# A change to a kernel

A Trainium2 kernel in raw Bass. Each change is traced through the code before it is run; then its result is given, and at the end why.

## The inputs

From the reference program:

~~~python
D_MODEL = 1024
BATCH = 1
SEQ = 256
DEPTH = 2
CTX_LEN = 256
GRID_W = 64
MLA_HEADS = 8
MLA_NOPE = 64
MLA_ROPE = 32
MLA_V = 64
MLA_QK = MLA_NOPE + MLA_ROPE
Q_LORA = 768
KV_LORA = 256
NA_HEADS = 8
NA_DIM = 64
NA_KH = 8
NA_KW = 16
D_FF = 4 * D_MODEL
N_BRANCH = 2
ROPE_BASE = 10000.0
ROPE_PAIRS = MLA_ROPE // 4
EPS = 1e-6
Q_BLOCK = 128
OFF_CQ = N_BRANCH * D_MODEL
OFF_CKV = OFF_CQ + Q_LORA
OFF_KR = OFF_CKV + KV_LORA
OFF_NA = OFF_KR + MLA_ROPE
IN_COLS = OFF_NA + 3 * NA_HEADS * NA_DIM
N_MIXERS = 4
F32 = jnp.float32
ML_HEADS = 4
ML_DK = 256
ML_DV = 512
ML_QK = ML_HEADS * ML_DK
ML_INNER = ML_HEADS * ML_DV
ML_CHUNK = 64
ML_SPLITS = (ML_QK, 2 * ML_QK, 2 * ML_QK + ML_INNER, 2 * ML_QK + 2 * ML_INNER, 2 * ML_QK + 3 * ML_INNER)
ML_PROJ = 2 * ML_QK + 3 * ML_INNER + 4 * ML_HEADS
AT_HEADS = 16
AT_KV_HEADS = 4
AT_GROUP = AT_HEADS // AT_KV_HEADS
AT_HEAD_DIM = 64
AT_WINDOW = 128
AT_BLOCK = 128
AT_Q = AT_HEADS * AT_HEAD_DIM
AT_KV = AT_KV_HEADS * AT_HEAD_DIM
def setup_inputs(seed=0):
    out = dict(first_inputs(seed))
    for name, value in second_inputs(seed + 1).items():
        if name != "x":
            out[name + "_2"] = value
    return out
def setup_inputs(seed=0):
    import zlib
    import numpy as np
    out = dict(_drawn_inputs(seed))
    spreads = {}
    factors = {'g_attn': 3.339,
     'g_qa': 8.0,
     'g_kva': 3.419,
     'g_mla_q': 8.0,
     'g_mla_k': 8.0,
     'g_na_q': 8.0,
     'g_na_k': 8.0,
     'rpb': 8.0,
     'ctx_2': 3.052,
     'ada_b_2': 8.0,
     'norm_g_2': 8.0,
     'ml_head_g_2': 8.0,
     'at_q_g_2': 8.0,
     'at_k_g_2': 8.0,
     'at_sink_2': 8.0}
    for name, (base, spread) in spreads.items():
        noise = np.random.default_rng([zlib.crc32(name.encode()), seed]).standard_normal(out[name].shape)
        drawn = base * np.exp(spread * noise) if base else spread * noise
        out[name] = __import__('jax').numpy.asarray(drawn.astype(out[name].dtype))
    for name, factor in factors.items():
        out[name] = (out[name] * factor).astype(out[name].dtype)
    return out
~~~

## The kernel

This version passes the check below. Parts that the changes do not touch are left out, as marked.

~~~python
from contextlib import ExitStack
import numpy as np
import concourse.bass as bass
from concourse import mybir
F32 = mybir.dt.float32
F32R = mybir.dt.float32r
ALU = mybir.AluOpType
ACT = mybir.ActivationFunctionType
AX = mybir.AxisListType
D = 1024
CTX = 256
LAT = 256
T = CTX + LAT
# ... lines 14 to 22 left out
    at = 0
# ... lines 24 to 59 left out
        at = slice(j0 - c + NA_KW - 1, j0 - c + 2 * NA_KW - 1)
# ... lines 61 to 82 left out
PARTS = {"c": (0, CTX, 1), "l": (CTX, T, 0)}
# ... lines 84 to 89 left out
        self.key, self.src, self.nk, self.n, self.i, self.slot = key, src, nk, n, i, i % NRAW
# ... lines 91 to 98 left out
        return self.key in POOL_PANELS
# ... lines 100 to 110 left out
    def cols(key, w, k0, nk, n0, n1, first=0):
        for a, at in enumerate(range(n0, n1, 256)):
# ... lines 113 to 169 left out
class Done:
    def __init__(self):
        self.at, self.counting = {}, True
    def up(self, signal, *names):
        signal.n += 1
        self.mark(signal, *names)
        return signal.sem, 1
    def mark(self, signal, *names):
        for x in names:
            self.at[x] = (signal.sem, signal.n)
# ... lines 180 to 191 left out
        self.psum, self.done, self.of, self.turn, self.held = psum, done, {}, 0, set()
# ... lines 193 to 195 left out
    def take(self, key, among=range(6), hold=False):
# ... lines 197 to 212 left out
def program(nc, d, out):
    with ExitStack() as ctx:
# ... lines 215 to 222 left out
        pe, ve, se, po = (Signal(sem(n)) for n in ("tensor_done", "vector_done", "scalar_done", "pool_done"))
        done = Done()
        up, mark = done.up, done.mark
# ... lines 226 to 248 left out
        with ExitStack() as mix:
# ... lines 250 to 256 left out
            with ExitStack() as st:
# ... lines 258 to 262 left out
                msums, mrms = sb([128, 2, 4, 8], F32, st), sb([128, 2, 4, 8], F32, st)
                mscr = sb([128, 4, 8], F32, st)
                gcol = sb([128, 2, 2], F32, st)
                mtabs = sb([128, 2, 4, 2, 2, 8], F32, st)
                nss = {n: sb([128, 3, 4, 8], F32, st) for n in "qk"}
                gq8 = sb([128, 1], F32, st)
# ... lines 269 to 279 left out
            nT = {"q": xT[:, 0:4, :], "k": xT[:, 4:8, :]}
            def ntok(n, tile, c0=0, c1=4):
                return nT[n][:, c0:c1, tile * 128:tile * 128 + 128]
# ... lines 283 to 303 left out
        with ExitStack() as mix:
# ... lines 305 to 308 left out
            with ExitStack() as st:
                vd = sb([128, 4, 4, 64], F32, st)
                qk = sb([128, 4, 4, 64], F32, st)
# ... lines 312 to 324 left out
        def S(n):
            return small[:, SMALL[n][0]:SMALL[n][1]]
        ident = C("ident")
        kept = nc.dram_tensor("x_between", (128, 8, LAT), F32, kind="Internal").ap()
        psum = ctx.enter_context(nc.psum_tensor(name("ps"), [128, 8, 512], F32))
        banks = Banks(psum, done)
        items = plan()
        at = {p.key: p for p in items}
        def kinds(c0, c1):
            return [(a, b, t) for a, b, t in ((0, CTX, 1), (CTX, T, 0)) if a < c1 and b > c0]
# ... lines 335 to 341 left out
        def head_units(l, kind, qT, kT, vt, base, y, bias_of=None, rms=None):
            units = []
            for q0 in (CTX,) if l else (CTX, 0) if kind == "M" else (0, CTX):
                for p in range(4):
                    at_ = [base(2 * p + g) for g in range(2)]
                    for xs in ((0,), (1,)) if q0 else ((0, 1),):
                        r = slice(q0 + xs[0] * 128, q0 + xs[-1] * 128 + 128)
                        tiles = slice(q0 // 128 + xs[0], q0 // 128 + xs[-1] + 1)
# ... lines 350 to 417 left out
        def tensor(e):
            banks.start()
            def bank(key, among=range(6), hold=False):
                had = banks.take(key, among, hold)
                if had is not None:
                    e.wait_ge(*done(("read", had)))
                return banks(key)
# ... lines 425 to 527 left out
            def softmax(s, units, PT, beside=None):
                n_u = len(units)
                for i in range(n_u + 3):
                    if i < n_u:
                        u = units[i]
                        par = i % 2
                        o = [bank(("s", s, i, g), (2 * par + g,)) for g in range(2)]
# ... lines 535 to 541 left out
                        if u["mask"]:
                            a, b, m = u["mask"]
                            for g in range(2):
                                t = e.matmul(o[g][:, a:b], ident, m, start=False, stop=True)
                        t.then_inc(*up(pe, ("full", ("s", s, i))))
                    if beside:
                        beside(i)
                    if 2 <= i < n_u + 2:
# ... lines 550 to 552 left out
                        for g in range(2):
                            o = bank(("pT", s, i2, g), (4 + g,))
                            if g == 0:
                                e.wait_ge(*done(("p", s, i2)))
                            for k in range(n):
                                for x in range(xs):
                                    t = e.transpose(o[:, (k * xs + x) * 128:(k * xs + x) * 128 + 128],
                                                    work[:, 2 * par + g, (x * n + k) * 128:(x * n + k) * 128 + 128], ident)
                        t.then_inc(*up(pe, ("full", ("pT", s, i2))))
                    if i >= 3:
# ... lines 563 to 565 left out
                        o = bank(("o", s, i3), (6 + par,))
# ... lines 567 to 574 left out
            def first_layer(l):
                last = l == 1
                q0 = CTX if last else 0
                tiles = [2, 3] if last else [0, 1, 2, 3]
# ... lines 579 to 582 left out
                for kind in ("ckv", "cq") if last else ("cq", "ckv"):
                    c0 = q0 if kind == "cq" else 0
# ... lines 585 to 599 left out
                o = bank(("lsums", l), (6,))
                e.wait_ge(*done(("sq+", "cq", l)))
                e.wait_ge(*done(("sq+", "ckv", l)))
                for x in range(2):
                    for tile in range(4) if x else tiles:
                        c = tile * 128 - (0 if x else q0)
                        t = e.matmul(o[:, 4 * x + tile:4 * x + tile + 1], work[:, 2 + x, c:c + 128], ones[:, 0:1], start=True, stop=True)
                t.then_inc(*up(pe, ("full", ("lsums", l))))
                for n, a in (("q", 0), ("q", 1), ("k", 0), ("k", 1)):
                    p = at["na", l, 2 * "qk".index(n) + a]
                    weights(p)
                    for tile in tiles if n == "q" else range(4):
                        tokens_left(("na", l, n, a, tile), p, 0, 256, xa, tile)
                    used(p)
                    if n == "q" and a == 0:
                        o = bank(("krT", l))
                        e.wait_ge(*done(("kr out", l)))
                        for tile in range(4):
                            t = e.transpose(o[:, tile * 32:tile * 32 + 32], utmp[1][0:32, tile * 128:tile * 128 + 128], ident[0:32, 0:32])
                        t.then_inc(*up(pe, ("full", ("krT", l))))
                for a in range(3):
                    p = at["uq", l, a]
                    weights(p)
                    for tile in tiles:
                        tokens_left(("uq", l, a, tile), p, 0, 256, lambda k: (cqh[:, k, :], cql[:, k, :]), tile,
                                    (lambda k: ("cqlo", l, k)) if a == 0 and tile == tiles[0] else None)
                    used(p)
                p = at["ukv", l, 0]
                weights(p)
                for tile in range(4):
                    for hf in range(2):
# ... lines 631 to 644 stand in the diff
                        weights(p)
                    tokens_left(("na", l, "v", a, tile), p, 0, 256, xa, tile, None, among)
                    if tile == 3:
# ... lines 648 to 653 stand in the diff
                        if h == 0:
                            e.wait_ge(*done(("q rope", l, tile)))
                        t = e.transpose(o[0:96, x * 128:x * 128 + 128], qtok[:, tile, h * 96:h * 96 + 96], ident)
                    t.then_inc(*up(pe, ("full", ("qT", l, h))))
                for h in range(8):
                    o = bank(("kT", l, h))
                    for tile in range(4):
                        if h == 0:
                            e.wait_ge(*done(("k normed", l, tile)))
                        t = e.transpose(o[0:96, tile * 128:tile * 128 + 128], ktok[:, tile, h, :], ident)
                    t.then_inc(*up(pe, ("full", ("kT", l, h))))
                mark(pe, ("mla feats", l))
                units = mla_units(l) + na_units(l)
                n_m = len(units) // 2
                def beside(i):
                    if i < 2:
                        for x in range(2):
                            values(1, 2 * i + x, (4 + 2 * i + x,))
                    if i == n_m - 1:
                        mark(pe, ("m scores", l))
                    if i == 2 * n_m - 1:
                        mark(pe, ("n scores", l))
                    if 0 <= i - 2 * n_m < 2:
                        p = at["gm", l, 0]
                        if i == 2 * n_m:
                            weights(p)
                        weight_left(("gm", l, 0, i - 2 * n_m), i - 2 * n_m, p, xa, q0, None, T, range(4))
                softmax(f"MN{l}", units, mPT, beside)
                used(at["gm", l, 0])
                for h in range(4):
                    for kind in ("gm", "gn", "mo", "no"):
# ... lines 685 to 688 left out
                        for j in range(2):
                            if kind in ("gm", "gn"):
                                weight_left((kind, l, h, j), j, p, xa, q0)
                            elif kind == "mo":
                                weight_left((kind, l, h, j), j, p, lambda k: (Mh[:, k, :], Ml[:, k, :]), q0,
                                            (lambda k: ("y", "M", l)) if h == 0 and j == 0 else None)
                            else:
                                weight_left((kind, l, h, j), j, p, lambda k: (Nh[:, k, :], Nl[:, k, :]), q0,
# ... lines 697 to 699 left out
                for a in range(3):
                    p = at["wo", l, a]
                    weights(p)
                    for j in range(2):
                        weight_left(("wo", l, 2 * a + j), j, p, lambda k: (gYh[:, k, :], gYl[:, k, :]), q0,
                                    (lambda k: ("ylo", l, k)) if a == 0 and j == 0 else None)
                    used(p)
                turn(s, at["wo", l, 3], ("wo", l), lambda k: (gYh[:, k, :], gYl[:, k, :]), parts, q0, vectors=2)
                if last:
# ... lines 709 to 711 left out
                    mark(pe, ("xa free", "s0", "c"))
                n = 0
                for kind, g in MLP_ORDER:
                    hh, hl = H[g % 2]
                    for a in range(4):
                        p = at[f"ff{kind}", l, 4 * g + a]
                        if kind == 2 and g == 3 and a == 3:
                            turn("s0" if last else "n1.1", p, ("ff2", l, g), lambda k: (hh[:, k, :], hl[:, k, :]), parts, q0, (1, 4))
# ... lines 720 to 724 left out
                        else:
                            for j in range(2):
                                if kind == 1:
                                    weight_left(keys[j], j, p, xa, q0)
                                else:
                                    weight_left(keys[j], j, p, lambda k: (hh[:, k, :], hl[:, k, :]), q0,
# ... lines 731 to 737 left out
                    if kind == 2:
                        mark(pe, ("ff2 end", l, g))
            def lstm_layer():
                s = "s0"
                for kind in ("mq", "mk"):
                    for a in range(4):
# ... lines 744 to 752 left out
                        if kind == "mk" and a == 0:
                            o = bank(("gsum",))
# ... lines 755 to 803 left out
                for i in range(19):
                    if i < 16:
# ... lines 806 to 808 left out
                        if i == 0:
                            e.wait_ge(*done("lstm qk"))
# ... lines 811 to 813 left out
                        t.then_inc(*up(pe, ("full", ("qk", i))))
# ... lines 815 to 874 left out
            def attention_layer():
                s = "s1"
                for n in range(2):
# ... lines 878 to 880 left out
                    for x in "cl":
                        tiles = [t for t in range(4) if PARTS[x][0] <= t * 128 < PARTS[x][1]]
# ... lines 883 to 895 left out
                                    t.then_inc(*up(pe, ("full", ("atkv", n, tile))))
# ... lines 897 to 955 left out
        def scalar(e):
# ... lines 957 to 970 left out
            def begin(p):
                hi_to(next_weight(p))
            def ada_out(i):
                r = i // 4
                if i % 4 == 3:
# ... lines 976 to 978 left out
                    e.activation(arow[r % 2][:, :], banks(("ada", r))[:, 0:256], ACT.Copy).then_inc(*up(se, ("row", r), ("read", ("ada", r))))
            def beside(p):
                for i in WITH.get(p.key, []):
                    ada_out(i)
# ... lines 983 to 994 left out
            def rms(s, x):
# ... lines 996 to 998 left out
                if x == "c" or s == "n2.1":
                    own()
                    e.activation(root[:, :], epst[:, :], ACT.Sqrt).then_inc(*up(se))
                e.wait_ge(*done(("full", key)))
                e.activation(rst[:, a:b], banks(key)[:, a:b], ACT.Sqrt, scale=1.0 / D, bias=epst[:, 0:1]).then_inc(
# ... lines 1004 to 1035 left out
            def out(key, o, i, func=ACT.Copy, *names, scale=1.0):
                e.wait_ge(*done(("full", key)))
                e.activation(o, i, func, scale=scale).then_inc(*up(se, ("read", key), *names))
            def softmax(s, units, PT, st, beside):
                nm, rs = st[0], st[1]
                n_u, spot = len(units), spots(units)
                for i in range(n_u + 3):
# ... lines 1043 to 1073 left out
                    beside(i)
# ... lines 1075 to 1077 left out
            def first_layer(l):
                last = l == 1
                q0 = CTX if last else 0
                nq = T - q0
                tiles = [2, 3] if last else [0, 1, 2, 3]
# ... lines 1083 to 1090 left out
                for x, kind in enumerate(("ckv", "cq") if last else ("cq", "ckv")):
                    h, gain, c0, acc, n_p = (cqh, S(f"gqa{l}"), q0, 2, 3) if kind == "cq" else (ckh, S(f"gkva{l}"), 0, 3, 1)
                    for a in range(n_p):
                        begin(at[kind, l, a])
                        for j in range(2):
# ... lines 1096 to 1099 left out
                            if x and c < 2:
                                first = "ckv" if last else "cq"
                                e.wait_ge(*done(("sq+", first, l)))
# ... lines 1103 to 1110 left out
                for x, n_c in enumerate((6, 2)):
                    r = slice(0 if x else tiles[0], 4)
                    e.activation(lrms[:, x, r], banks(key)[:, 4 * x + r.start:4 * x + 4], ACT.Sqrt, scale=1.0 / (128 * n_c),
                                 bias=epst[:, 0:1]).then_inc(*up(se, ("lrt", l), ("read", key)))
# ... lines 1115 to 1118 left out
                def values(a, tile):
                    key = ("na", l, "v", a, tile)
                    out(key, nvt[:, tile, a * 256:a * 256 + 256], banks(key)[:, 0:256], ACT.Copy, ("Nv", l))
                for n, a in (("q", 0), ("q", 1), ("k", 0), ("k", 1)):
                    tl = tiles if n == "q" else [0, 1, 2, 3]
                    p = at["na", l, 2 * "qk".index(n) + a]
                    begin(p)
                    for tile in tl:
                        key = ("na", l, n, a, tile)
                        out(key, ntok(n, tile, 2 * a, 2 * a + 2), banks(key)[:, 0:256].rearrange("p (c t) -> p c t", c=2))
                    beside(p)
# ... lines 1130 to 1132 left out
                    if a == 1:
# ... lines 1134 to 1137 left out
                        for tile in tl:
                            e.activation(work[:, tile, :].rearrange("p (c t) -> p c t", c=4), ntok(n, tile), ACT.Square).then_inc(
                                *up(se, ("nsq", l, n, tile)))
                    if n == "k" and a == 0:
                        r = slice(tiles[0], 4)
                        e.wait_ge(*done(("ns", l, "q")))
                        e.activation(nss["q"][:, 1, r], nss["q"][:, 0, r], ACT.Sqrt).then_inc(*up(se, ("nrt", l, "q")))
                for a in range(3):
                    if a:
                        begin(at["uq", l, a])
                    for tile in tiles:
                        key = ("uq", l, a, tile)
                        if a == 0 and tile == tiles[0]:
                            e.wait_ge(*done(("lrms", l)))
                        out(key, qtok[:, tile, a * 256:a * 256 + 256], banks(key)[:, 0:256], ACT.Copy, scale=lrms[:, 0, tile:tile + 1])
                    if a == 0:
                        e.wait_ge(*done(("ns", l, "k")))
                        e.activation(nss["k"][:, 1], nss["k"][:, 0], ACT.Sqrt).then_inc(*up(se, ("nrt", l, "k")))
# ... lines 1156 to 1158 left out
                e.wait_ge(*done(("nsum", l, "k", 3)))
                own()
                for x, tile in enumerate(tiles):
                    if x >= 2:
                        e.wait_ge(*done(("hsum", l, "q", tile - 2)))
                    e.activation(sq[tile % 2], qtok[:, tile].rearrange("p (h e) -> p h e", e=96), ACT.Square).then_inc(
                        *up(se, ("hsq", l, "q", tile)))
                for tile in range(4):
                    for hf in range(2):
                        key = ("ukv", l, tile, hf)
                        o = banks(key).rearrange("p (h e) -> p h e", e=128)
                        e.wait_ge(*done(("full", key)))
                        r = lrms[:, 1, tile:tile + 1]
                        e.activation(ktok[:, tile, hf * 4:hf * 4 + 4, 0:64], o[:, :, 0:64], ACT.Copy, scale=r).then_inc(
                            *up(se, ("k out", l, tile, hf)))
                    e.wait_ge(*done(("hsum", l, "q", tiles[-2 + tile % 2]) if tile < 2 else ("hsum", l, "k", tile - 2)))
# ... lines 1175 to 1194 stand in the diff
                        key = (n + "T", l, h)
                        e.wait_ge(*done(("full", key)))
                        if h == 0:
                            e.wait_ge(*done(("gcol", l)))
                        for a, b, m in kinds(first, T):
                            e.activation(dst[:, h, a:b], banks(key)[0:96, a - first:b - first], ACT.Copy,
                                         scale=gcol[0:96, 0 if n == "q" else 1, 1 - m:2 - m]).then_inc(*up(se, ("read", key)))
                mark(se, ("MT act", l))
                e.wait_ge(*done(("mla feats", l)))
                e.dma_start(bias[0].rearrange("p h i j -> p (h i j)"), d["window"][l, 0]).then_inc(s_bias[0], 16)
                begin(at["na", l, 5])
                units = mla_units(l) + na_units(l)
                def among_units(i):
                    if i < 2:
                        for x in range(2):
                            values(1, 2 * i + x)
# ... lines 1211 to 1219 left out
                for h in range(4):
                    for kind, sg in (("gm", utmp), ("gn", utmp2)):
# ... lines 1222 to 1228 left out
                        beside(at[kind, l, h])
# ... lines 1230 to 1236 left out
                    for j in range(2):
                        c = 2 * h + j
                        e.wait_ge(*done(("ymix", l, c)))
                        e.activation(gYh[:, c, q0:T], utmp2[j][:, 0:nq], ACT.Copy).then_inc(*up(se, ("yhi", l, c)))
                    beside(at["mo", l, h])
                    beside(at["no", l, h])
# ... lines 1243 to 1249 left out
                beside(at["wo", l, 3])
# ... lines 1251 to 1253 left out
                for kind, g in MLP_ORDER:
                    for a in range(4):
                        begin(at[f"ff{kind}", l, 4 * g + a])
                        if kind == 2 and g == 3 and a == 3:
# ... lines 1258 to 1261 left out
                            beside(at["ff2", l, 15])
                            continue
                        for j in range(2):
                            c = 2 * a + j
                            key = (f"ff{kind}", l, g, c)
                            if kind == 1:
                                if m >= 2:
                                    e.wait_ge(*done(("hsq", l, m - 2)))
                                out(key, utmp[m % 2][:, q0:T], banks(key)[:, 0:nq], ACT.Relu, ("relu", l, m))
# ... lines 1271 to 1273 left out
                                e.activation(H[g % 2][0][:, c, q0:T], utmp2[m % 2][:, q0:T], ACT.Copy).then_inc(*up(se, ("hhi", l, m)))
# ... lines 1275 to 1277 left out
                        beside(at[f"ff{kind}", l, 4 * g + a])
# ... lines 1279 to 1288 left out
            def lstm_layer():
                s = "s0"
                turned(s, "cl")
                for kind, dst, sc_ in (("mq", lqT, 0.0625), ("mk", lkT, 1.0)):
# ... lines 1293 to 1387 left out
            def attention_layer():
# ... lines 1389 to 1394 left out
                for tile in range(4):
                    e.activation(work[:, tile, 0:256].rearrange("p (h e) -> p h e", e=64), qk[:, tile], ACT.Square).then_inc(
# ... lines 1397 to 1399 left out
                e.activation(ass_[:, 1], ass_[:, 0], ACT.Sqrt).then_inc(*up(se, "akrt"))
# ... lines 1401 to 1403 left out
                def query_root(half):
                    r = slice(half * 8, half * 8 + 8)
                    e.wait_ge(*done(("aqs", half)))
                    e.activation(arms[:, :, r], asums[:, :, r], ACT.Sqrt).then_inc(*up(se, ("aqrt", half)))
# ... lines 1408 to 1464 left out
        def vector(e):
            nxt, rows, taken = [0], [0], [AT_START]
            def own():
                e.wait_ge(ve.sem, ve.n)
            def tt(o, a, b, op, *names):
                e.tensor_tensor(o, a, b, op).then_inc(*up(ve, *names))
            def ts(o, a, s1_, s2_, o1, o2, *names):
                if s2_ is None:
                    e.tensor_scalar(o, a, s1_, None, o1).then_inc(*up(ve, *names))
                else:
                    e.tensor_scalar(o, a, s1_, s2_, o1, o2).then_inc(*up(ve, *names))
            def stt(o, a, s_, b, o1, o2, *names):
                e.scalar_tensor_tensor(o, a, s_, b, o1, o2).then_inc(*up(ve, *names))
            def lo_to(i):
                while nxt[0] <= min(i, len(items) - 1):
                    p = items[nxt[0]]
                    for a in range(2):
                        if not p.whole and not p.on_pool():
                            e.wait_ge(*done(("hi", p.i, a)))
                            e.tensor_tensor(p.half(wlo[p.buf], a), p.half(raw[p.slot], a), p.half(whi[p.buf], a).bitcast(F32),
                                            ALU.subtract).then_inc(*up(ve, ("lo", p.i, a)))
                    nxt[0] += 1
            def begin(p):
                lo_to(next_weight(p))
# ... lines 1489 to 1497 left out
            def beside(p):
                for i in WITH.get(p.key, []):
                    if i % 4 == 0:
                        rows_out()
                    taken[0] = i + 1
# ... lines 1503 to 1516 left out
            def rms(s, x):
                a, b, _ = PARTS[x]
                e.wait_ge(*done(("rt", s, x)))
                e.reciprocal(rst[:, a:b], rst[:, a:b]).then_inc(*up(ve))
# ... lines 1521 to 1558 left out
            def rsqrt_fine(r, s_, a, dim, sums_ready, root):
                own()
                ts(s_, s_, 1.0 / dim, EPS, ALU.mult, ALU.add, sums_ready)
                e.wait_ge(*done(root))
                e.reciprocal(r, r).then_inc(*up(ve))
                own()
                tt(a, r, r, ALU.mult)
                own()
                tt(a, a, s_, ALU.mult)
                own()
                ts(a, a, -0.5, 1.5, ALU.mult, ALU.add)
                own()
                tt(r, r, a, ALU.mult)
                own()
# ... lines 1573 to 1583 left out
            def softmax(s, units, st, beside):
                nm, rs = st[0], st[1]
                n_u, spot = len(units), spots(units)
                for i in range(n_u + 4):
                    if i < n_u:
# ... lines 1589 to 1593 left out
                        if u["bias"]:
                            e.wait_ge(*u["bready"])
                            near = st[2][:, spot[i]]
                            for g in range(2):
                                v = banks(("s", s, i, g))[:, 256:512]
                                e.tensor_tensor_reduce(v, v, u["bias"][g], 1.0, NEG, ALU.add, ALU.max, near[:, g:g + 1]).then_inc(*up(ve))
                            e.tensor_reduce(mv, both[:, :, 0:256].rearrange("p g (x n) -> p g x n", x=1), AX.X, ALU.max,
                                            negate=True).then_inc(*up(ve))
# ... lines 1602 to 1614 left out
                    if 1 <= i <= n_u:
# ... lines 1616 to 1621 left out
                        e.reciprocal(r, r).then_inc(*up(ve))
# ... lines 1623 to 1640 left out
                    beside(i)
# ... lines 1642 to 1644 left out
            def first_layer(l):
                last = l == 1
                q0 = CTX if last else 0
                nq = T - q0
                tiles = [2, 3] if last else [0, 1, 2, 3]
# ... lines 1650 to 1656 left out
                ts(gcol[:, 0], S(f"gmqc{l}"), 96 ** -0.5, None, ALU.mult, None)
                e.tensor_copy(gcol[:, 1], S(f"gmkc{l}")).then_inc(*up(ve, ("gcol", l)))
                e.wait_ge(s_const, 16)
                cs = C("rope1").rearrange("p (t s a f) -> p t s a f", t=2, s=2, a=2)
                for i, n in enumerate(("gmq", "gmk")):
                    g_ = S(f"{n}{l}")[:, 64:96].rearrange("p (a s f) -> p a s f", a=2, s=2)
                    rope_tables(mtabs[:, i], cs, g_[:, :, 0], g_[:, :, 1])
                for kind in ("ckv", "cq") if last else ("cq", "ckv"):
                    h, lo_, gain, c0, acc, n_p = ((cqh, cql, S(f"gqa{l}"), q0, 2, 3) if kind == "cq" else
                                                  (ckh, ckl, S(f"gkva{l}"), 0, 3, 1))
                    for a in range(n_p):
                        begin(at[kind, l, a])
                        for j in range(2):
# ... lines 1670 to 1676 left out
                            stt(lo_[:, c, c0:T], banks(key)[:, 0:T - c0], gain[:, c:c + 1], h[:, c, c0:T].bitcast(F32), ALU.mult,
                                ALU.subtract, ("read", key), ("cqlo" if kind == "cq" else "cklo", l, c))
                begin(at["kr", l, 0])
                begin(at["na", l, 0])
                e.wait_ge(*done(("lrt", l)))
                for x in range(2):
                    r = lrms[:, x, 0 if x else tiles[0]:4]
                    e.reciprocal(r, r).then_inc(*up(ve, ("lrms", l)))
                ts(gq8[:, :], S(f"gnq{l}"), 0.125, None, ALU.mult, None, ("gq8", l))
                beside(at["na", l, 0])
                for n, a in (("q", 1), ("k", 1)):
                    p = at["na", l, 2 * "qk".index(n) + a]
                    begin(p)
                    beside(p)
                    tl = tiles if n == "q" else [0, 1, 2, 3]
                    if n == "k":
                        begin(at["uq", l, 0])
                    for tile in tl:
                        e.wait_ge(*done(("nsq", l, n, tile)))
                        e.tensor_reduce(nss[n][:, 0, tile], work[:, tile, :].rearrange("p (h e) -> p h e", e=64), AX.X,
                                        ALU.add).then_inc(*up(ve, ("nsum", l, n, tile)))
                    if n == "q":
                        begin(at["na", l, 2])
                        beside(at["na", l, 2])
                    r = slice(tl[0], 4)
                    rsqrt_fine(nss[n][:, 1, r], nss[n][:, 0, r], nss[n][:, 2, r], 64, ("ns", l, n), ("nrt", l, n))
                    if n == "k":
                        begin(at["uq", l, 1])
                    for tile in tl:
                        v = ntok(n, tile).rearrange("p c (h e) -> p c h e", e=64)
                        g_ = nss[n][:, 1, tile].rearrange("p (c h) -> p c h", h=2).unsqueeze(3).to_broadcast([128, 4, 2, 64])
                        tt(v, v, g_, ALU.mult, ("na normed", l, n, tile))
                begin(at["uq", l, 2])
                e.wait_ge(*done(("krt", l)))
                for tile in range(4):
                    e.tensor_copy(ktok[:, tile, :, 64:96], krt[:, tile, :].unsqueeze(1).to_broadcast([128, 8, 32])).then_inc(
                        *up(ve, ("kr bc", l, tile)))
# ... lines 1714 to 1717 left out
                def head_sums(n, tile, *names):
                    e.wait_ge(*done(("hsq", l, n, tile)))
                    e.tensor_reduce(msums[:, "qk".index(n), tile], sq[tile % 2], AX.X, ALU.add).then_inc(
                        *up(ve, ("hsum", l, n, tile), *names))
# ... lines 1722 to 1724 left out
                        tab = [mtabs[:, i, k, tile - 2].unsqueeze(1).to_broadcast([128, 8, 2, 8]) for k in range(4)]
                        rope(x[:, :, :, 0], x[:, :, :, 1], tab, tm, *names)
                def head_values(tile):
                    for hf in range(2):
                        key = ("ukv", l, tile, hf)
                        vv = mvt[:, tile, hf * 256:hf * 256 + 256].rearrange("p (h e) -> p h e", e=64)
                        e.wait_ge(*done(("k out", l, tile, hf)))
                        ts(vv, banks(key).rearrange("p (h e) -> p h e", e=128)[:, :, 64:128], lrms[:, 1, tile:tile + 1], None, ALU.mult,
                           None, ("read", key))
                for tile in tiles:
                    head_sums("q", tile, ("q rope", l, tile))
                    head_rope(qtok[:, tile].rearrange("p (h e) -> p h e", e=96), 0, tile, ("q rope", l, tile))
                    if tile >= 2:
                        head_values(tile - 2)
                for tile in range(4):
                    if tile < 2:
# ... lines 1741 to 1756 stand in the diff
                begin(at["na", l, 4])
                beside(at["na", l, 4])
                for n, dst in (("q", mqT), ("k", mkT)):
                    first = q0 if n == "q" else 0
# ... lines 1761 to 1770 stand in the diff
                for h in range(4):
                    for kind in ("gm", "gn", "mo"):
                        if h or kind != "gm":
                            begin(at[kind, l, h])
                        beside(at[kind, l, h])
                    for j in range(2):
                        key, u = ("mo", l, h, j), utmp[j][:, 0:nq]
                        e.wait_ge(*done(("full", key)))
                        e.wait_ge(*done(("sig", l, "gm", h, j)))
                        tt(u, banks(key)[:, 0:nq], u, ALU.mult, ("read", key))
                    begin(at["no", l, h])
                    beside(at["no", l, h])
                    for j in range(2):
                        c = 2 * h + j
                        key, u = ("no", l, h, j), utmp2[j][:, 0:nq]
                        e.wait_ge(*done(("full", key)))
                        e.wait_ge(*done(("sig", l, "gn", h, j)))
                        tt(u, banks(key)[:, 0:nq], u, ALU.mult, ("read", key))
# ... lines 1789 to 1792 left out
                        tt(gYl[:, c, q0:T], u, gYh[:, c, q0:T].bitcast(F32), ALU.subtract, ("ylo", l, c))
# ... lines 1794 to 1809 left out
                beside(at["wo", l, 3])
                after = "s0" if last else "n1.1"
                m = n = 0
                for kind, g in MLP_ORDER:
                    for a in range(4):
                        begin(at[f"ff{kind}", l, 4 * g + a])
                        if kind == 2 and g == 3 and a == 3:
# ... lines 1817 to 1821 left out
                            beside(at["ff2", l, 15])
                            continue
                        for j in range(2):
                            c = 2 * a + j
                            if kind == 1:
                                u, v = utmp[m % 2][:, q0:T], utmp2[m % 2][:, q0:T]
                                e.wait_ge(*done(("relu", l, m)))
                                tt(v, u, u, ALU.mult, ("hsq", l, m))
                                e.wait_ge(*done(("hhi", l, m)))
                                own()
                                tt(H[g % 2][1][:, c, q0:T], v, H[g % 2][0][:, c, q0:T].bitcast(F32), ALU.subtract, ("hlo", l, g, c))
# ... lines 1833 to 1837 left out
                        beside(at[f"ff{kind}", l, 4 * g + a])
# ... lines 1839 to 1850 left out
            def lstm_layer():
                s = "s0"
                e.wait_ge(s_zone, 16)
                def select(h):
                    for dr in range(2):
                        if h:
                            e.wait_ge(*done(("full", ("bro", h - 1, dr))))
                        e.tensor_copy(sel[dr][:, :], ident[0:8, dr * 4 + h:dr * 4 + h + 1].to_broadcast([8, 128])).then_inc(
                            *up(ve, ("sel", h, dr)))
                zf, zb = Z("zf"), Z("zb")
                for o, m in ((tri[0], zb), (tri[1], zf)):
                    ts(o[:, :], m[:, 384:512], -1.0, None, ALU.is_ge, None)
                for a in range(4):
                    begin(at["mq", a])
                    beside(at["mq", a])
# ... lines 1866 to 1868 left out
                for tile in range(4):
                    tt(lg[:, tile].rearrange("p a b h -> p (a b h)"), banks(key)[:, tile * 128 + 112:tile * 128 + 128], S("gateb"),
# ... lines 1871 to 1880 left out
                for dr, order in ((0, (0, 1, 2, 3)), (1, (1, 0, 3, 2))):
                    e.memset(pre[:, dr, order[0]], 0.0).then_inc(*up(ve))
# ... lines 1883 to 1885 left out
                for a in range(4):
                    begin(at["mk", a])
                    beside(at["mk", a])
                    if a == 0:
                        key = ("gsum",)
                        e.wait_ge(*done(("full", key)))
                        e.tensor_copy(Bs[:, :, :].rearrange("p t (a h) -> p a t h", a=2),
                                      banks(key)[:, 0:32].rearrange("p (a t h) -> p a t h", a=2, t=4)).then_inc(*up(ve, ("read", key)))
# ... lines 1894 to 1922 left out
                for i in range(19):
                    if i < 16:
                        n = lstm_width(LSTM_UNITS[i][1])
                        x0, x1 = (work[:, 2 * (i % 2) + dr, 0:n] for dr in range(2))
                        r0, r1 = (col[:, i % 4, 12 + dr:13 + dr] for dr in range(2))
                        e.wait_ge(*done(("full", ("qk", i))))
                        for dr, (x, r) in enumerate(((x0, r0), (x1, r1))):
                            ec, de = col[:, i % 4, 4 + dr:5 + dr], col[:, i % 4, 8 + dr:9 + dr]
                            e.wait_ge(*done(("gx", i, dr)))
                            e.tensor_tensor_reduce(x, banks(("qk", i))[:, 0:n], x, 1.0, 0.0, ALU.mult, ALU.add, de).then_inc(
# ... lines 1933 to 1939 left out
                            e.reciprocal(r, de).then_inc(*up(ve))
# ... lines 1941 to 1997 left out
            def attention_layer():
# ... lines 1999 to 2014 left out
                for tile in range(4):
                    e.wait_ge(*done(("aksq", tile)))
                    e.tensor_reduce(ass_[:, 0, tile], work[:, tile, 0:256].rearrange("p (h e) -> p h e", e=64), AX.X,
                                    ALU.add).then_inc(*up(ve))
# ... lines 2019 to 2023 left out
                for tile in range(4):
# ... lines 2025 to 2030 left out
                    e.tensor_copy(kd[:, tile, :, 0, :], v).then_inc(*up(ve))
                    e.tensor_copy(kd[:, tile, :, 1, :], v).then_inc(*up(ve, ("k heads", tile)))
                begin(at["atq", 1])
                for half in range(2):
                    r = slice(half * 8, half * 8 + 8)
                    for tile in range(2):
                        e.wait_ge(*done(("aqsq", half, tile)))
                        e.tensor_reduce(asums[:, tile, r], aPT[half][:, tile, :].rearrange("p (h e) -> p h e", e=64), AX.X,
                                        ALU.add).then_inc(*up(ve))
# ... lines 2040 to 2063 left out
            e.memset(ones[:, :], 1.0).then_inc(*up(ve))
            e.memset(power[:, :], -0.5).then_inc(*up(ve))
            e.memset(epst[:, :], EPS).then_inc(*up(ve, "ones"))
            for n in "bs":
                e.memset(sc[n][:, :, :], 0.0).then_inc(*up(ve, "sc zero"))
# ... lines 2069 to 2080 left out
        def gpsimd(e):
# ... lines 2082 to 2098 left out
            for l in range(2):
                q0 = CTX if l else 0
# ... lines 2101 to 2122 left out
        done.counting = False
# ... lines 2124 to 2143 left out
        for name, key in (("bada", "b_ada"), ("gattn", "g_attn"), ("gqa", "g_qa"), ("gkva", "g_kva"), ("gmlp", "g_mlp"),
                          ("badas", "ada_b_2"), ("gnorm", "norm_g_2")):
# ... lines 2146 to 2148 left out
        for name, key in (("gmqc", "g_mla_q"), ("gmkc", "g_mla_k")):
# ... lines 2150 to 2165 left out
    for name, key in (("xT", "x"), ("ctxT", "ctx"), ("ctx2T", "ctx_2")):
# ... lines 2167 to 2178 left out
~~~

## The check

Each version is built for the chip and then run in the instruction-level simulator with its race detector on. The run must end, and the outputs must be finite and agree with the reference within bounds. A version can fail by a data race, a semaphore race, a deadlock, NaN or inf, wrong values, a read of memory that it has not written, or a refusal by the build. The simulator fills memory that was never written with NaN and refuses most reads of bytes that still belong to an earlier tile. The race detector takes semaphore waits and drains, with what follows from them, as order. Queue order serves between TensorE's matmuls and transposes, except in the row-tile case below; on another engine it does not order a compute instruction's write after an earlier compute instruction's read, whatever the distance. It also counts as data races, when nothing orders them, two engines on one PSUM bank and 32-partition quadrant, reads included; two matmuls from different row tiles of one tiling mode into one bank and quadrant; and two Pool instructions in which different Q7 cores both read or both write the same 16 partitions, the cores being counted from each operand's start partition. A wait on an engine's compute instruction covers its earlier compute instructions. Most reads of SBUF or PSUM bytes last written under another tensor's name are refused, padding included.

## Change 1, to the kernel above

~~~diff
--- before.py
+++ after.py
@@ -631,14 +631,6 @@
                         tokens_left(("ukv", l, tile, hf), p, hf * 512, hf * 512 + 512, lambda k: (ckh[:, k, :], ckl[:, k, :]), tile,
                                     (lambda k: ("cklo", l, k)) if tile == 0 and hf == 0 else None)
                 used(p)
-                for n, tl in (("q", tiles), ("k", [0, 1, 2, 3])):
-                    for c in range(4):
-                        o = bank(("n" + n + "T", l, c))
-                        for i, tile in enumerate(tl):
-                            if c == 0:
-                                e.wait_ge(*done(("na normed", l, n, tile)))
-                            t = e.transpose(o[:, i * 128:i * 128 + 128], ntok(n, tile, c, c + 1).rearrange("p c t -> p (c t)"), ident)
-                        t.then_inc(*up(pe, ("full", ("n" + n + "T", l, c))))
                 def values(a, tile, among=range(6)):
                     p = at["na", l, 4 + a]
                     if tile == 0:
@@ -648,6 +640,14 @@
                         used(p)
                 for tile in range(4):
                     values(0, tile)
+                for n, tl in (("q", tiles), ("k", [0, 1, 2, 3])):
+                    for c in range(4):
+                        o = bank(("n" + n + "T", l, c))
+                        for i, tile in enumerate(tl):
+                            if c == 0:
+                                e.wait_ge(*done(("na normed", l, n, tile)))
+                            t = e.transpose(o[:, i * 128:i * 128 + 128], ntok(n, tile, c, c + 1).rearrange("p c t -> p (c t)"), ident)
+                        t.then_inc(*up(pe, ("full", ("n" + n + "T", l, c))))
                 for h in range(8):
                     o = bank(("qT", l, h))
                     for x, tile in enumerate(tiles):
@@ -1175,20 +1175,23 @@
                     e.wait_ge(*done(("kr bc", l, tile)))
                     own()
                     e.activation(sq[tile % 2], ktok[:, tile], ACT.Square).then_inc(*up(se, ("hsq", l, "k", tile)))
+                def head_root(n):
+                    x, a = "qk".index(n), tiles[0] if n == "q" else 0
+                    e.wait_ge(*done(("ms", l, n)))
+                    e.activation(mrms[:, x, a:4], msums[:, x, a:4], ACT.Sqrt).then_inc(*up(se, ("mrt", l, n)))
+                begin(at["na", l, 4])
+                for tile in range(4):
+                    if tile == 3:
+                        head_root("k")
+                    values(0, tile)
+                beside(at["na", l, 4])
                 for n, r0 in (("q", q0), ("k", 0)):
-                    for c in range(0, 4, 2):
+                    for c in range(4):
                         key = ("n" + n + "T", l, c)
                         e.wait_ge(*done(("gq8", l)))
                         out(key, nT[n][:, c, r0:T], banks(key)[:, 0:T - r0], ACT.Copy, scale=gq8[:, 0:1] if n == "q" else S(f"gnk{l}"))
                 mark(se, ("NT act", l))
-                for x, n in enumerate("kq"):
-                    a = tiles[0] if n == "q" else 0
-                    e.wait_ge(*done(("ms", l, n)))
-                    e.activation(mrms[:, 1 - x, a:4], msums[:, 1 - x, a:4], ACT.Sqrt).then_inc(*up(se, ("mrt", l, n)))
-                begin(at["na", l, 4])
-                for tile in range(4):
-                    values(0, tile)
-                beside(at["na", l, 4])
+                head_root("q")
                 for n, dst in (("q", mqT), ("k", mkT)):
                     first = (q0 if n == "q" else 0)
                     for h in range(0, 8, 2):
@@ -1741,16 +1744,8 @@
                         head_values(tile + 2)
                     head_sums("k", tile)
                     head_rope(ktok[:, tile], 1, tile)
-                for n, r0 in (("q", q0), ("k", 0)):
-                    for c in range(1, 4, 2):
-                        key = ("n" + n + "T", l, c)
-                        e.wait_ge(*done(("full", key)))
-                        ts(nT[n][:, c, r0:T], banks(key)[:, 0:T - r0], gq8[:, 0:1] if n == "q" else S(f"gnk{l}"), None, ALU.mult, None,
-                           ("read", key))
-                mark(ve, ("NT dve", l))
                 a = tiles[0]
                 rsqrt_fine(mrms[:, 1], msums[:, 1], mscr[:, :, :], 96, ("ms", l, "k"), ("mrt", l, "k"))
-                rsqrt_fine(mrms[:, 0, a:4], msums[:, 0, a:4], mscr[:, a:4], 96, ("ms", l, "q"), ("mrt", l, "q"))
                 for tile in range(4):
                     w = ktok[:, tile]
                     tt(w, w, mrms[:, 1, tile].unsqueeze(2).to_broadcast([128, 8, 96]), ALU.mult, ("k normed", l, tile))
@@ -1761,10 +1756,11 @@
                     for h in range(1, 8, 2):
                         key = (n + "T", l, h)
                         e.wait_ge(*done(("full", key)))
-                        for a, b, m in kinds(first, T):
-                            ts(dst[:, h, a:b], banks(key)[0:96, a - first:b - first], gcol[0:96, "qk".index(n), 1 - m:2 - m], None,
+                        for x, b, m in kinds(first, T):
+                            ts(dst[:, h, x:b], banks(key)[0:96, x - first:b - first], gcol[0:96, "qk".index(n), 1 - m:2 - m], None,
                                ALU.mult, None, ("read", key))
-                mark(ve, ("MT dve", l))
+                rsqrt_fine(mrms[:, 0, a:4], msums[:, 0, a:4], mscr[:, a:4], 96, ("ms", l, "q"), ("mrt", l, "q"))
+                mark(ve, ("MT dve", l), ("NT dve", l))
                 begin(at["na", l, 5])
                 units = mla_units(l) + na_units(l)
                 softmax(f"MN{l}", units, mst, lambda i: begin(at["gm", l, 0]) if i == len(units) else None)
~~~

### Trace

1. The hunks, in diff order.
 - Tensor: the `nqT`/`nkT` transposes move from before `def values` to after `values(0, 0..3)`. They use PSUM banks from `range(6)` and the signal `pe`.
 - Scalar: a new `head_root(n)` holds the wait on `("ms", l, n)` and the Sqrt into `mrms`. `begin(at["na", l, 4])`, the four `values(0, tile)` and `beside` move before the `nqT`/`nkT` copies. `head_root("k")` stands before tile 3.
 - Scalar: the `nT` copies now take all four `c`, not only 0 and 2. `head_root("q")` follows, before the even-head `qT`/`kT` copies.
 - Vector: the odd `nT` copies and the `("NT dve", l)` mark are removed. The q `rsqrt_fine` leaves its place behind the k one.
 - Vector: in the odd-head copy loop the variable `a` becomes `x`. The q `rsqrt_fine` now follows that whole loop, and both marks come after it.

2. Do the tensor transposes and the scalar copies still agree in order? Tensor now issues `("na", l, "v", 0, 0..3)`, then `nqT` 0..3, then `nkT` 0..3, then `qT` and `kT`. Scalar consumes `values(0, 0..3)`, then `nqT` 0..3 and `nkT` 0..3. Both sequences match. Each `out` waits on `("full", key)` and posts `("read", key)`, so a bank taken again has its reader's signal.

3. Are the removed vector copies covered? The removed block held `e.wait_ge(*done(("full", key)))` for c = 1 and 3 and posted `("read", key)`. Scalar's `for c in range(4)` now does both for the same keys, into `nT[n][:, c, r0:T]`. The scale is the same `gq8` or `gnk`, behind the wait on `("gq8", l)`. No odd bank is left without a reader.

4. Can `head_root("k")` before tile 3 stall? It waits on `("ms", l, "k")`, which the first `ts` of vector's k `rsqrt_fine` posts. Vector reaches that after `head_values` and `head_sums("k", tile)`, which wait on `("k out", ...)` and `("hsq", l, "k", tile)`. Scalar posts all of those before `begin(at["na", l, 4])`. With the odd `nT` copies gone, nothing printed makes vector wait there on `values(0, 3)` or on the `nT` transposes. This wait is met.

5. Does the variable rename matter? `a = tiles[0]` is 0 for l = 0 and 2 for l = 1. The copy loop used to rebind `a`. With `for x, b, m in kinds(first, T)` the value survives, so `mrms[:, 0, a:4]` in the moved call has the intended range. The slice arithmetic `x - first:b - first` is unchanged. This place is sound.

6. Is the q root needed before the `qT` transposes? Tensor waits only on `("q rope", l, tile)` before `e.transpose(o[0:96, ...], qtok[...], ident)`. The `kT` transposes wait on `("k normed", l, tile)`, which depends on the k root alone. So the later q root does not itself hold back `qT` or `kT`. Who uses `mrms[:, 0]` afterwards is in left-out lines, though `head_units` takes an `rms` argument.

7. Who posts what `head_root("q")` waits on? It runs `e.wait_ge(*done(("ms", l, "q")))`. The name is given by `ts(s_, s_, 1.0 / dim, EPS, ALU.mult, ALU.add, sums_ready)` inside `rsqrt_fine(..., ("ms", l, "q"), ("mrt", l, "q"))`. The wait value is the vector count at that `ts`. In the new vector order that `ts` stands after the loops `for n, dst in (("q", mqT), ("k", mkT))` and `for h in range(1, 8, 2)`. Vector must therefore first pass `("full", ("qT", l, 1))` through 7 and `("full", ("kT", l, 1))` through 7.

8. Where is scalar at that time? The order is `mark(se, ("NT act", l))`, then `head_root("q")`, then the loop `for h in range(0, 8, 2)` over q and k. ScalarE's queue is strict FIFO, as the Trainium skill states on its PSUM page, so no even-head copy starts before the q root's wait is met. No `("read", ("qT", l, 0))` can appear until then.

9. Does tensor need those even reads before the last odd `full`? Every `qT` and `kT` takes `bank(key)` with `among=range(6)`, and `bank` runs `e.wait_ge(*done(("read", had)))` for the former holder. There are 16 keys for six banks. The selection inside `take` is left out, so two cases follow.
 - With plain rotation, `qT` 0..5 fill the six banks once scalar has read the `nkT` keys. Vector reads 1, 3 and 5. `qT` 6 falls on the bank of `qT` 0 and waits for scalar's read. Vector waits for the full signal of `qT` 7, which stands behind `qT` 6 on the tensor queue.
 - With the most favourable choice, which reuses only banks that vector has freed, the unread even keys pile up: `qT` 0, 2, 4, 6, then `kT` 0 and `kT` 2. That is six banks with `kT` 3 still to come. `kT` 3 must take one of them and wait for scalar.

10. The cycle closes in either case. Scalar at `head_root("q")` waits for vector's q `ts`. Vector waits for an odd `full`, at the latest `("kT", l, 3)`. Tensor waits for an even `read`, which scalar issues only after `head_root("q")`. Banks 6 and 7 are no outlet, because the printed calls name them explicitly, as in `(6 + par,)`, and `range(6)` excludes them.

11. Could the name `("ms", l, "q")` be met earlier? The printed `head_sums("q", tile, ("q rope", l, tile))` posts `hsum` and `q rope`, not `ms`. `Done.mark` overwrites an earlier entry with the latest one in any case, and the looked-up value is that of the counting of the whole program. The old code had the q `rsqrt_fine` before the odd loop, where this wait needed no `qT` read.

12. Is another fault met first? The moved reads in steps 2 to 5 are ordered by `full` and `read` signals. `mrms`, `msums` and `mscr` slices are as before, and `rsqrt_fine` begins with `own()`. No new operand type or buffer appears. Nothing in the printed lines fails before l = 0 reaches the `qT`/`kT` block.

13. Forecast: the cycle occurs in layer 0 on every schedule, since all three waits are in fixed queue order and six banks cannot hold the evacuations that scalar withholds. A deadlock among scalar, vector and tensor is expected before any output can be compared.

Verdict before the run: it deadlocks (chance of passing: 3 in 100).

### Result

The version deadlocked.

~~~text
DeadlockException: Deadlock detected!
simulate(): machine quiescent with 46 timeline(s) still parked — deadlock:
  core 0 I-106: parked on SemWait { wait: SyncWait { sync_type: semaphore, id: 101, ant_name: Some("vector_done_2"), wait_mode: sem_ge_imm, wait_value: Some(212), wait_reg: None }, receive_overhead_ns: 0 }
  core 0 I-14881: parked on SemWait { wait: SyncWait { sync_type: semaphore, id: 100, ant_name: Some("tensor_done_1"), wait_mode: sem_ge_imm, wait_value: Some(79), wait_reg: None }, receive_overhead_ns: 7 }
  core 0 I-1887: parked on SemWait { wait: SyncWait { sync_type: semaphore, id: 102, ant_name: Some("scalar_done_3"), wait_mode: sem_ge_imm, wait_value: Some(159), wait_reg: None }, receive_overhead_ns: 29 }
[cut]
~~~

## Trying a fix

Steps 7 to 10 found it. The message's parked waits on tensor_done_1 (79) and scalar_done_3 (159) fit that cycle; the list is cut and does not say whose they are. The repair must post ("ms", l, "q") before vector's first odd-head wait.

~~~diff
--- before.py
+++ after.py
@@ -1752,4 +1752,5 @@
                 begin(at["na", l, 4])
                 beside(at["na", l, 4])
+                rsqrt_fine(mrms[:, 0, a:4], msums[:, 0, a:4], mscr[:, a:4], 96, ("ms", l, "q"), ("mrt", l, "q"))
                 for n, dst in (("q", mqT), ("k", mkT)):
                     first = q0 if n == "q" else 0
@@ -1760,5 +1761,4 @@
                             ts(dst[:, h, x:b], banks(key)[0:96, x - first:b - first], gcol[0:96, "qk".index(n), 1 - m:2 - m], None,
                                ALU.mult, None, ("read", key))
-                rsqrt_fine(mrms[:, 0, a:4], msums[:, 0, a:4], mscr[:, a:4], 96, ("ms", l, "q"), ("mrt", l, "q"))
                 mark(ve, ("MT dve", l), ("NT dve", l))
                 begin(at["na", l, 5])
~~~

Vector now posts the q sums after the k heads and before any wait on qT or kT. Its wait for the q root needs scalar only to finish the values and nT copies, which tensor feeds without a qT read. Scalar then reads even heads while vector reads odd ones. The remaining risk is weight or ada traffic in left-out lines around the earlier begin(at["na", l, 4]), or an ordering that the removed vector copies used to give; both look smaller than the fault cured. Chance of passing: 83 in 100.

The patched version passed the check.

The run confirms that, with the q `rsqrt_fine` before the odd-head loop, the kernel passes the check; it was not run on a chip. The patch cures the fault. That the post must come before vector's first odd-head wait was too strict: this cycle asks only that it come before the first odd `full` that needs a bank whose even key scalar has not read, and `head_root("q")` behind scalar's even-head copies would break it too (neither was run). Scalar's evacuation of all four `nT` chunks and its later q root stay. What goes is the placing of vector's q `rsqrt_fine` behind the odd copies: these now wait for the q root again. That the earlier `begin` and `beside` bring no trouble was a guess at left-out lines, which the pass bears out.

## Why change 1 failed

An engine that waits for a signal holds back everything behind it in its queue, so nothing ahead of that signal's post may need what stands behind the wait. This follows from the printed queue orders and from `bank`, which waits on the former holder's `read`. Before the change the q `rsqrt_fine` stood ahead of both `qT`/`kT` copy loops.

The ring comes from the code's semaphore waits, so a chip would likely hang too (not run); the Trainium skill's page on debugging hangs lists unsatisfiable semaphore waits as a cause.

The trace in hindsight. The forecast was right. Steps 7 to 10 decided it, and they hold. Step 9 worked without the left-out body of `take`: its second case, with six unread even keys before `kT` 3, is the furthest that any choice among `range(6)` can get. Step 6 leaves the users of `mrms[:, 0]` to left-out lines, and step 11 infers how `done` counts the whole program; neither carries the verdict. The pass of the patched version settles that the reordered transposes and the `head_root("k")` of step 4 do not deadlock in the simulator.

To carry over. When a computation is moved later on one engine, list the engines waiting for its signal and check that nothing now ahead of it needs, directly or through another engine, anything that those engines do only behind their wait, such as reading a PSUM bank free.
